# A change to a kernel

A Trainium2 kernel in raw Bass. Each change is traced through the code before it is run; then its result is given, and at the end why.

## The inputs

From the reference program:

~~~python
D_MODEL = 1024
BATCH = 1
SEQ = 256
DEPTH = 2
N_MIXERS = 2
N_HEADS = 16
HEAD_DIM = D_MODEL // N_HEADS
Q_BLOCK = 128
CONV_WIDTH = 31
D_FF = 7 * D_MODEL // 2
N_EXPERTS = 8
TOP_K = 2
EPS = 1e-6
N_EVEN = (DEPTH + 1) // 2
N_ODD = DEPTH // 2
kernel_name = "fox_conformer_moe_hybrid"
_drawn_inputs = setup_inputs
def setup_inputs(seed: int = 0) -> dict:
    key = jax.random.key(seed)
    ks = jax.random.split(key, 32)
    D, F, E, H, W = D_MODEL, D_FF, N_EXPERTS, N_HEADS, CONV_WIDTH
    nrm = lambda k, shape, fan_in: jax.random.normal(k, shape, jnp.float32) * (fan_in ** -0.5)
    gain = lambda k, shape: 1.0 + 0.02 * jax.random.normal(k, shape, jnp.float32)
    bias = lambda k, shape: 0.02 * jax.random.normal(k, shape, jnp.float32)
    return {
        "x": jax.random.normal(ks[0], (BATCH, SEQ, D), jnp.float32),
        "attn_norm": gain(ks[1], (N_EVEN, D)),
        "w_qkv": nrm(ks[2], (N_EVEN, D, 3 * D), D),
        "w_fgate": nrm(ks[3], (N_EVEN, D, H), D),
        "b_fgate": jax.random.uniform(ks[4], (N_EVEN, H), jnp.float32, 1.0, 4.0),
        "w_attn_out": nrm(ks[5], (N_EVEN, D, D), D),
        "conv_norm": gain(ks[6], (N_ODD, D)),
        "w_pw1": nrm(ks[7], (N_ODD, D, 2 * D), D),
        "b_pw1": bias(ks[8], (N_ODD, 2 * D)),
        "w_dw": nrm(ks[9], (N_ODD, W, D), W),
        "b_dw": bias(ks[10], (N_ODD, D)),
        "conv_ln_g": gain(ks[11], (N_ODD, D)),
        "conv_ln_b": bias(ks[12], (N_ODD, D)),
        "w_pw2": nrm(ks[13], (N_ODD, D, D), D),
        "b_pw2": bias(ks[14], (N_ODD, D)),
        "dense_norm": gain(ks[15], (N_EVEN, D)),
        "w_dense_gate": nrm(ks[16], (N_EVEN, D, F), D),
        "w_dense_up": nrm(ks[17], (N_EVEN, D, F), D),
        "w_dense_down": nrm(ks[18], (N_EVEN, F, D), F),
        "moe_norm": gain(ks[19], (N_ODD, D)),
        "w_router": nrm(ks[20], (N_ODD, D, E), D),
        "w_exp_gate": nrm(ks[21], (N_ODD, E, D, F), D),
        "w_exp_up": nrm(ks[22], (N_ODD, E, D, F), D),
        "w_exp_down": nrm(ks[23], (N_ODD, E, F, D), F),
        "final_norm": gain(ks[24], (D,)),
    }
def setup_inputs(seed=0):
    import zlib
    import numpy as np
    out = dict(_drawn_inputs(seed))
    spreads = {}
    factors = {'b_pw1': 3.569, 'conv_ln_b': 2.685, 'final_norm': 2.851}
    for name, (base, spread) in spreads.items():
        noise = np.random.default_rng([zlib.crc32(name.encode()), seed]).standard_normal(out[name].shape)
        drawn = base * np.exp(spread * noise) if base else spread * noise
        out[name] = __import__('jax').numpy.asarray(drawn.astype(out[name].dtype))
    for name, factor in factors.items():
        out[name] = (out[name] * factor).astype(out[name].dtype)
    return out
~~~

## The kernel

This version passes the check below. Parts that the changes do not touch are left out, as marked.

~~~python
from contextlib import ExitStack
import concourse.bass as bass
from concourse import mybir
def build_trunk(nc, x_in, attn_norm, w_qkv, w_fgate, b_fgate, w_attn_out, conv_norm, w_pw1, b_pw1, w_dw, b_dw,
                conv_ln_g, conv_ln_b, w_pw2, b_pw2, dense_norm, w_dense_gate, w_dense_up, w_dense_down,
                moe_norm, w_router, w_exp_gate, w_exp_up, w_exp_down, final_norm, out):
    f32, f32r, i32, u32 = mybir.dt.float32, mybir.dt.float32r, mybir.dt.int32, mybir.dt.uint32
    ALU, ACT, AX = mybir.AluOpType, mybir.ActivationFunctionType, mybir.AxisListType
    P = 128
    _, SEQ, D = x_in.shape
    T = SEQ // P
    KD = D // P
    H = w_fgate.shape[2]
    HD = D // H
    F = w_dense_gate.shape[2]
    E = w_exp_gate.shape[1]
    TAPS = w_dw.shape[1]
    EPS = 1e-6
    NC = 512
    UNIT = 4 * NC
    CH = F // NC
    RAW, SPLIT = 6, 3
    MASKED = -1e30
    CAP = P
    EXTRA = 4
    PASSES = E + EXTRA
    U_QKV = 0
    U_WO = U_QKV + 2 * (3 * D // NC)
    U_DENSE = U_WO + 2 * (D // NC)
    U_PW1 = U_DENSE + 6 * CH
    U_PW2 = U_PW1 + 2 * (2 * D // NC)
    U_EXP = U_PW2 + 2 * (D // NC)
    U_PASS = 6 * CH
    ROUNDS = U_PASS // RAW
    assert U_PASS % RAW == 0 and RAW % SPLIT == 0
    ctx = ExitStack()
    with ctx:
# ... lines 38 to 57 left out
        before = sb("before", [P, P])
# ... lines 59 to 100 left out
        PAD = TAPS - 1
        with ExitStack() as region:
            glu = sb("glu", [P, KD, PAD + SEQ], f32, region)
            sig = sb("sig", [P, 4, SEQ], f32, region)
# ... lines 105 to 108 left out
            var_e = sb("var_e", [P, SEQ], f32, region)
            std = sb("std", [P, SEQ], f32, region)
            rstd = sb("rstd", [P, SEQ], f32, region)
        DIAG = KD * SEQ // P
        diag = sq[:, :, :].rearrange("p c s -> p (c s)").rearrange("p (i m) -> p i m", m=P)
        r_hi = sb("r_hi", [P, T, D], f32r)
        r_lo = sb("r_lo", [P, T, D], f32r)
        rank_d = sb("rank_d", [P, T, P], f32r)
        y_hi = sb("y_hi", [P, D], f32r)
        y_lo = sb("y_lo", [P, D], f32r)
        pick = sb("pick", [P, T, P], f32r)
        put = sb("put", [P, SEQ], f32r)
# ... lines 121 to 136 left out
        sel = sb("sel", [P, EXTRA, E])
        prod = sb("prod", [P, 2, T, EXTRA, E])
        plan_f = sb("plan_f", [P, EXTRA + 1])
        plan = sb("plan", [P, EXTRA + 1], i32)
        comb_r = sb("comb_r", [P, PASSES, T, 2], f32r)
        rank, comb = tables[:, 0], tables[:, 1]
        ps = ctx.enter_context(nc.psum_tensor("ps", [P, 8, NC], f32))
# ... lines 144 to 146 left out
        unit_used = sem("unit_used")
# ... lines 148 to 167 left out
        q_out = sem("q_out")
        k_out = sem("k_out")
# ... lines 170 to 196 left out
        sig_ready = sem("sig_ready")
        glu_ready = sem("glu_ready")
# ... lines 199 to 223 left out
        plan_ready = sem("plan_ready")
        pick_ready = sem("pick_ready")
        put_ready = sem("put_ready")
        gather_mm = sem("gather_mm")
        gather_a = sem("gather_a")
        gather_v = sem("gather_v")
        slot_w_mm = sem("slot_w_mm")
        slot_w_ready = sem("slot_w_ready")
        y_hi_ready = sem("y_hi_ready")
        y_ready = sem("y_ready")
# ... lines 234 to 242 stand in the diff
        EXPERT = dict(tiles=1, gate=0, up=1, y=2)
        SUM = 4
        WD = w_dw.shape[1] * KD
        A_PW1, A_DW, A_G, A_B = 2 * P, 2 * P + 2 * KD, 2 * P + 3 * KD, 2 * P + 4 * KD
        block = ctx.enter_context(nc.Block())
        @block.sync
        def _(sp):
            def load(s, src, r=0):
                if s >= RAW or not isinstance(r, int):
                    sp.wait_ge(split_ready, s - RAW + 1 + RAW * r)
                k = src.shape[0] // P
                sp.dma_start(raw[:, s % RAW, :].rearrange("p (k n) -> p k n", k=k),
                             src.rearrange("(k p) n -> p k n", p=P)).then_inc(raw_in[s % RAW], 16)
            def load_columns(s, w, c, r=0):
                for half in range(2):
                    load(s + half, w[half * D // 2:(half + 1) * D // 2, bass.ds(c * NC, NC)], r)
            def load_swiglu(s, wg, wu, wd, r=0):
                def down(s, c, r):
                    for half in range(2):
                        load(s + half, wd[bass.ds(c * NC + half * (NC // 2), NC // 2), :], r)
                load_columns(s, wg, 0, r)
                load_columns(s + 2, wu, 0, r)
                with sp.Fori(0, CH - 1) as i:
                    load_columns(s + 4, wg, i + 1, r + i)
                    load_columns(s + 6, wu, i + 1, r + i)
                    down(s + 8, i, r + i)
                down(s + 6 * CH - 2, CH - 1, r)
            for t in range(T):
                sp.dma_start(x[:, t, :], x_in[0, t * P:(t + 1) * P, :]).then_inc(x_in_sem[t], 16)
            for c in range(3 * D // NC):
                load_columns(U_QKV + 2 * c, w_qkv[0], c)
            for c in range(D // NC):
                load_columns(U_WO + 2 * c, w_attn_out[0], c)
            load_swiglu(U_DENSE, w_dense_gate[0], w_dense_up[0], w_dense_down[0])
            for g, c in enumerate((0, 2, 1, 3)):
                load_columns(U_PW1 + 2 * g, w_pw1[0], c)
            for c in range(D // NC):
                load_columns(U_PW2 + 2 * c, w_pw2[0], c)
            def load_expert(e, p):
                load_swiglu(U_EXP, w_exp_gate[0, e], w_exp_up[0, e], w_exp_down[0, e], ROUNDS * p)
            with sp.Fori(0, E) as p:
                load_expert(p, p)
            sp.wait_ge(plan_ready, 1)
            extra = sp.value_load(plan[0:1, EXTRA:EXTRA + 1], min_val=0, max_val=EXTRA - 1)
            with sp.If(extra > 0):
# ... lines 288 to 295 stand in the diff
                             rows[:, t, h * NC:(h + 1) * NC]).then_inc(stored, 16)
            sp.wait_ge(stored, 16 * 4)
        @block.gpsimd
        def _(gp):
# ... lines 300 to 305 left out
            for i, row in enumerate((attn_norm[0], dense_norm[0], conv_norm[0])):
# ... lines 307 to 310 left out
            for i, (tile, value) in enumerate((
                    (ones[:, :], 1.0), (mean_w[:, :], 1.0 / D), (upto[:, :], 1.0),
# ... lines 313 to 339 left out
            nc.gpsimd.memset(glu[:, :, 0:PAD], 0.0).then_inc(glu_clear, 1)
# ... lines 341 to 360 left out
        def _(act):
            def high(s, r=0):
                act.wait_ge(raw_in[s % RAW], 16 * (s // RAW + 1) + 16 * r)
                if s >= SPLIT or not isinstance(r, int):
                    act.wait_ge(unit_used, s - SPLIT + 1 + RAW * r)
                nc.scalar.copy(w_hi[:, s % SPLIT, :], raw[:, s % RAW, :]).then_inc(hi_ready, 1)
            def norm_sums(k, order):
                nc.scalar.activation(tick[:, 1:2], tick[:, 0:1], ACT.Sqrt)
                for i, (t, h) in enumerate(order):
# ... lines 370 to 373 left out
                    nc.scalar.activation(rows[:, t, h * NC:(h + 1) * NC], x[:, t, h * NC:(h + 1) * NC], ACT.Square,
# ... lines 375 to 377 left out
            def turned_high(k, bank):
                for g, (t, half) in enumerate(BY_HALF):
                    act.wait_ge(turn_mm, 4 * k + g + 1)
                    nc.scalar.copy(c_hi[:, 4 * half:4 * half + 4, t * P:(t + 1) * P],
                                   ps[:, bank + g, :].rearrange("p (b m) -> p b m", b=4)).then_inc(c_hi_ready, 1)
            def hid_high(q, tiles, up):
                act.wait_ge(hidT_mm, q + 1)
                nc.scalar.copy(h_hi[:, 0:tiles].rearrange("p t b m -> p t (b m)"),
                               ps[:, up:up + tiles, :]).then_inc(h_hi_ready, 1)
            def silu(s, tiles, gate_bank, r):
                act.wait_ge(unit_used, s + 2 + RAW * r)
                nc.scalar.activation(gate[:, 0:tiles, :], ps[:, gate_bank:gate_bank + tiles, :],
                                     ACT.Silu).then_inc(silu_ready, 1)
            def swiglu_first(s, q, L, r=0):
                high(s + 2, r)
                high(s + 3, r)
                silu(s, L["tiles"], L["gate"], r)
                high(s + 4, r)
                high(s + 5, r)
            def swiglu_loop(s, q, L, r=0):
                with act.Fori(0, CH - 1) as i:
                    hid_high(q + i, L["tiles"], L["up"])
                    high(s + 6, r + i)
                    high(s + 7, r + i)
                    silu(s + 4, L["tiles"], L["gate"], r + i)
                    for j in range(8, 12):
                        high(s + j, r + i)
            act.wait_ge(tick_ready, 1)
            norm_sums(0, BY_TILE)
            high(0)
            turned_high(0, 4)
            high(1)
            high(2)
# ... lines 411 to 414 left out
            for g in range(4):
                if g:
                    high(2 * g + 1)
                    high(2 * g + 2)
                if g < 2:
                    act.wait_ge(unit_used, U_QKV + 2 * g + 2)
# ... lines 421 to 423 left out
                    banks = slice(4 * g, 4 * g + 4)
                    nc.scalar.activation(q_even[0:HD, cols, :], ps[0:HD, banks, 0:SEQ], ACT.Copy,
                                         scale=HD ** -0.5)
                    nc.scalar.activation(q_odd[HD:P, cols, :], ps[HD:P, banks, 0:SEQ], ACT.Copy,
                                         scale=HD ** -0.5).then_inc(q_out, 1)
            for s in range(U_QKV + 9, U_QKV + 12):
                high(s)
# ... lines 431 to 434 left out
            for h in range(2):
                act.wait_ge(unit_used, U_QKV + 10 + 2 * h)
                nc.scalar.copy(v_sb[:, :, h * NC:(h + 1) * NC], ps[:, 2 * h:2 * h + 2, :]).then_inc(v_out, 1)
                if h == 0:
                    high(U_WO)
                    high(U_WO + 1)
                else:
                    high(U_WO + 2)
# ... lines 443 to 460 left out
            high(U_WO + 3)
            for s in range(U_WO + 4, U_WO + 6):
                high(s)
            norm_sums(1, BY_HALF)
            turned_high(2, 4)
            swiglu_first(U_DENSE, 0, DENSE)
            swiglu_loop(U_DENSE, 0, DENSE)
            hid_high(CH - 1, T, DENSE["up"])
            high(U_PW1)
            high(U_PW1 + 1)
            norm_sums(2, BY_TILE)
            turned_high(3, 4)
            high(U_PW1 + 2)
            def tap_diagonals(first, count):
                for i in range(first, first + count):
                    c = PE_BLOCKS[i // PE_TAPS]
                    col = (DVE_TAPS + i % PE_TAPS) * KD + c
                    if i >= DIAG:
                        act.wait_ge(diag_used, i - DIAG + 1)
                    nc.scalar.activation(diag[:, i % DIAG, :], ident[:, :], ACT.Copy,
                                         scale=prm_T[:, col:col + 1]).then_inc(diag_ready, 1)
            for j in range(2):
                for i, s in enumerate(range(U_PW1 + 4 * j + 3, U_PW1 + 4 * j + 6)):
                    high(s)
                    if j == 1:
                        tap_diagonals(4 * i, 4)
                act.wait_ge(unit_used, U_PW1 + 4 * j + 4)
                if j == 0:
                    act.wait_ge(prm_ready, 1)
                else:
# ... lines 491 to 497 stand in the diff
            for b in range(1, KD):
                tap_diagonals(b * PE_TAPS, PE_TAPS)
                c = PE_BLOCKS[b - 1]
                if c >= KD // 2:
                    act.wait_ge(diag_used, b * PE_TAPS)
                    nc.scalar.activation(cv[:, c, :], ps[:, c, 0:SEQ], ACT.Identity,
# ... lines 504 to 518 left out
            for s in range(U_PW2 + 3, U_EXP + 2):
                high(s)
# ... lines 521 to 525 left out
            high(U_EXP + 2)
            act.wait_ge(dlt_ready, 1)
            nc.scalar.activation(ex[:, :], dlt[:, :], ACT.Exp).then_inc(ex_ready, 1)
            def gathered(n, quarter, bank):
                act.wait_ge(gather_mm, n)
                dst = c_hi if quarter == 0 else c_lo
# ... lines 532 to 538 stand in the diff
                high(U_EXP + 4, r)
# ... lines 540 to 561 stand in the diff
            chain = [0]
            def link(ins):
                chain[0] += 1
                ins.then_inc(dve_step, 1)
                dve.wait_ge(dve_step, chain[0])
            def low(s, r=0):
                dve.wait_ge(hi_ready, s + 1 + RAW * r)
                nc.vector.tensor_tensor(w_lo[:, s % SPLIT, :], raw[:, s % RAW, :], w_hi[:, s % SPLIT, :],
                                        ALU.subtract).then_inc(split_ready, 1)
            def norm(k, slot, gain_in):
                dve.wait_ge(ss_ready, 4 * (k + 1))
                link(nc.vector.tensor_tensor(ms[:, :], ss[:, :, 0], ss[:, :, 1], ALU.add))
                nc.vector.tensor_scalar(ms[:, :], ms[:, :], 1.0 / D, EPS, ALU.mult, ALU.add).then_inc(ms_ready, 1)
# ... lines 575 to 581 left out
                for t, h in BY_HALF:
                    at = slice(h * NC, (h + 1) * NC)
                    nc.vector.scalar_tensor_tensor(rows[:, t, at], x[:, t, at], rs[:, t:t + 1], bc[:, slot, at],
                                                   ALU.mult, ALU.mult).then_inc(rows_ready, 1)
            def turned_low(k, bank, base):
                for g, (t, half) in enumerate(BY_HALF):
                    dve.wait_ge(c_hi_ready, base + g + 1)
                    nc.vector.tensor_tensor(c_lo[:, 4 * half:4 * half + 4, t * P:(t + 1) * P],
                                            ps[:, bank + g, :].rearrange("p (b m) -> p b m", b=4),
                                            c_hi[:, 4 * half:4 * half + 4, t * P:(t + 1) * P],
                                            ALU.subtract).then_inc(c_ready, 1)
            def add_quarter(t, h, bank):
                nc.vector.tensor_tensor(x[:, t, h * NC:(h + 1) * NC], x[:, t, h * NC:(h + 1) * NC], ps[:, bank, :],
                                        ALU.add).then_inc(x_ready, 1)
            def add_projection(s, h, done):
                if h == 0:
                    dve.wait_ge(unit_used, s + 2)
                    add_quarter(0, 0, 4)
                    add_quarter(1, 0, 5)
                else:
                    dve.wait_ge(bank_done, done)
                    add_quarter(0, 1, 6)
                    dve.wait_ge(unit_used, s + 4)
                    add_quarter(1, 1, 7)
            def hid_low(q, tiles, up):
                dve.wait_ge(h_hi_ready, q + 1)
                nc.vector.tensor_tensor(h_lo[:, 0:tiles].rearrange("p t b m -> p t (b m)"),
                                        ps[:, up:up + tiles, :],
                                        h_hi[:, 0:tiles].rearrange("p t b m -> p t (b m)"),
                                        ALU.subtract).then_inc(h_ready, 1)
            def hidden(s, q, tiles, up, r):
                dve.wait_ge(unit_used, s + 2 + RAW * r)
                dve.wait_ge(silu_ready, q + 1)
                nc.vector.tensor_tensor(hid[:, 0:tiles, :], gate[:, 0:tiles, :], ps[:, up:up + tiles, :],
                                        ALU.mult).then_inc(hid_ready, 1)
            def swiglu_first(s, q, L, r=0):
                for j in range(2, 6):
# ... lines 619 to 630 stand in the diff
            low(0)
            turned_low(0, 4, 0)
            low(1)
            low(2)
# ... lines 635 to 640 left out
            for g in range(5):
                if g:
                    low(2 * g + 1)
                    low(2 * g + 2)
                if g in (2, 3):
# ... lines 646 to 652 stand in the diff
            nc.vector.tensor_copy(narrow[0:2 * H, :], ps[0:2 * H, 4, 0:SEQ]).then_inc(narrow_out, 1)
            low(U_QKV + 11)
            dve.wait_ge(fg_mm, 1)
            dve.wait_ge(small_in[1], 16)
# ... lines 657 to 661 left out
            low(U_WO)
# ... lines 663 to 666 left out
            low(U_WO + 1)
# ... lines 668 to 672 left out
            link(nc.vector.tensor_scalar(narrow[:, :], ps[:, 7, 0:SEQ], -1.0, None, ALU.mult))
            link(nc.vector.tensor_copy(neg_c_hi[:, :], narrow[:, :]))
            nc.vector.tensor_tensor(neg_c_lo[:, :], narrow[:, :], neg_c_hi[:, :], ALU.subtract).then_inc(cT_out, 1)
            low(U_WO + 2)
# ... lines 677 to 693 left out
            for t, h in BY_HALF:
                heads = slice(h * H // 2, (h + 1) * H // 2)
                nc.vector.tensor_tensor(rows[:, t, h * NC:(h + 1) * NC].rearrange("p (h d) -> p h d", d=HD),
# ... lines 697 to 700 left out
            low(U_WO + 3)
            low(U_WO + 4)
            add_projection(U_WO, 0, 0)
            low(U_WO + 5)
# ... lines 705 to 707 left out
            low(U_DENSE + 2)
            dve.wait_ge(prm_mm, 1)
            nc.vector.tensor_copy(prm_T[:, :], ps[:, 4, 0:3 * P]).then_inc(prm_ready, 1)
            for s in range(U_DENSE + 3, U_DENSE + 6):
# ... lines 712 to 718 stand in the diff
                if i < 3:
                    dve.wait_ge(bank_done, 1 + i + 1)
                else:
                    dve.wait_ge(unit_used, U_DENSE + U_PASS)
                add_quarter(t, h, DENSE["y"] + i)
            norm(2, 2, bc_in[2])
            turned_low(3, 4, 12)
            low(U_PW1 + 2)
# ... lines 727 to 729 left out
            def conv_tap(c, tap):
                src = glu[:, c, tap:tap + SEQ]
# ... lines 732 to 741 left out
                if c >= KD // 2 and tap == DVE_TAPS - 1:
# ... lines 743 to 747 left out
            def conv_taps(blocks, first, last):
                for tap in range(first, last):
                    for c in blocks:
                        conv_tap(c, tap)
            for j in range(2):
                for i, s in enumerate(range(U_PW1 + 4 * j + 3, U_PW1 + 4 * j + 6)):
                    low(s)
                    if j == 1:
                        if i == 0:
                            dve.wait_ge(glu_ready, KD // 2)
                        if i < 2:
                            conv_taps(range(KD // 2), 2 * i, 2 * i + 2)
# ... lines 760 to 777 stand in the diff
                two = cv[:, 2 * i:2 * i + 2, :]
                nc.vector.tensor_tensor(two, two, ps[:, 4:5, 0:SEQ].to_broadcast([P, 2, SEQ]),
                                        ALU.subtract).then_inc(dev_ready, 1)
            dve.wait_ge(var_mm, 1)
            nc.vector.tensor_scalar(var_e[:, :], ps[:, 5, 0:SEQ], EPS, None, ALU.add).then_inc(var_ready, 1)
# ... lines 783 to 785 left out
            for i in range(KD // 2):
                two = cv[:, 2 * i:2 * i + 2, :]
                nc.vector.tensor_tensor(two, two, rstd[:, None, :].to_broadcast([P, 2, SEQ]),
# ... lines 789 to 794 left out
            link(nc.vector.tensor_tensor(x[:, :, :], x[:, :, :], bc[:, 2:3, :].to_broadcast([P, T, D]), ALU.add))
            low(U_PW2 + 3)
            low(U_PW2 + 4)
            add_projection(U_PW2, 0, 0)
            low(U_PW2 + 5)
# ... lines 800 to 809 left out
            low(U_EXP + 2)
            dve.wait_ge(narrow_mm, 2)
            nc.vector.tensor_copy(narrow[0:2 * E, :], ps[0:2 * E, 4, 0:SEQ]).then_inc(narrow_out, 1)
# ... lines 813 to 839 left out
            def make_pick(p):
                for t in range(T):
                    ins = nc.vector.tensor_scalar(pick[:, t, :], slot_row[:, :], rank[:, t, bass.ds(p, 1)], None,
                                                  ALU.is_equal)
                ins.then_inc(pick_ready, 1)
# ... lines 845 to 849 left out
            def make_put(p):
                dve.wait_ge(rank_row_mm, p + 1)
                nc.vector.tensor_scalar(put[:, :], ps[:, EXPERT["y"] + 1, 0:SEQ],
                                        slot_col[:, 0:1], None, ALU.is_equal).then_inc(put_ready, 1)
            def gathered(n, quarter, bank):
                dve.wait_ge(gather_mm, n)
                dst = c_hi if quarter == 1 else c_lo
                nc.vector.tensor_copy(dst[:, 4:8, 0:P],
                                      ps[:, bank, :].rearrange("p (b m) -> p b m", b=4)).then_inc(gather_v, 1)
            make_pick(0)
# ... lines 860 to 867 left out
            gathered(3, 1, 1)
            link(nc.vector.tensor_tensor_scan(nth[:, :], ones[:, 0:E], over[:, :], 0.0, ALU.mult, ALU.add))
            for j in range(EXTRA):
                nc.vector.scalar_tensor_tensor(sel[:, j, :], nth[:, :], float(j + 1), over[:, :],
                                               ALU.is_equal, ALU.mult)
            link(nc.vector.tensor_reduce(plan_f[:, EXTRA:EXTRA + 1], over[:, :], AX.X, ALU.add))
            link(nc.vector.tensor_tensor(prod[:, 0, 0], sel[:, :, :], eight[:, None, :].to_broadcast([P, EXTRA, E]),
                                         ALU.mult))
            link(nc.vector.tensor_reduce(plan_f[:, 0:EXTRA], prod[:, 0, 0], AX.X, ALU.add))
            nc.vector.tensor_copy(plan[:, :], plan_f[:, :]).then_inc(plan_ready, 1)
            gathered(4, 3, 3)
            for i in range(2):
                for t in range(T):
                    ins = nc.vector.tensor_tensor(prod[:, i, t], sel[:, :, :],
                                                  tables[:, i, t, None, 0:E].to_broadcast([P, EXTRA, E]), ALU.mult)
            link(ins)
            link(nc.vector.tensor_reduce(tables[:, :, :, E:PASSES], prod[:, :, :, :, :], AX.X, ALU.add))
            nc.vector.tensor_scalar(rank[:, :, E:PASSES], rank[:, :, E:PASSES], -float(CAP), None, ALU.add)
# ... lines 886 to 892 stand in the diff
                hidden(U_EXP + 2, q, 1, EXPERT["up"], r)
# ... lines 894 to 919 stand in the diff
            norm(4, 1, bc_in[4])
        @block.tensor
        def _(pe):
            mm = nc.tensor.matmul
            def moving(dst, hi, lo, s, at, start, stop):
                wh, wl = w_hi[:, s % SPLIT, at:at + NC], w_lo[:, s % SPLIT, at:at + NC]
                mm(dst, hi, wh, start=start, stop=False, skip_group_check=True)
                mm(dst, hi, wl, start=False, stop=False, skip_group_check=True)
                return mm(dst, lo, wh, start=False, stop=stop, skip_group_check=True)
            def turn_rows(k, bank):
                for g, (t, half) in enumerate(BY_HALF):
                    pe.wait_ge(rows_ready, 4 * k + g + 1)
                    for b in range(4):
                        at = (4 * half + b) * P
                        last = nc.tensor.transpose(ps[:, bank + g, b * P:(b + 1) * P], rows[:, t, at:at + P], ident[:, :])
                    last.then_inc(turn_mm, 1)
            def column_unit(s, half, bank, tiles, r=0, tell=False):
                pe.wait_ge(split_ready, s + 1 + RAW * r)
                for t in range(tiles):
                    for k in range(4):
                        kk = 4 * half + k
                        last = moving(ps[:, bank + t, :], c_hi[:, kk, t * P:(t + 1) * P],
                                      c_lo[:, kk, t * P:(t + 1) * P], s, k * NC, kk == 0, kk == KD - 1)
# ... lines 943 to 956 stand in the diff
                return last.then_inc(unit_used, 1)
            def narrow_product(cat, n, cols):
                for k in range(KD):
                    if k % 4 == 0:
                        pe.wait_ge(c_ready, cols + k // 2 + 2)
                    for part in (c_hi, c_lo):
                        last = mm(ps[:, 4, 0:SEQ], cat[:, 2 * n * k:2 * n * k + P], part[:, k, :],
                                  start=k == 0 and part is c_hi, stop=k == KD - 1 and part is c_lo)
                last.then_inc(narrow_mm, 1)
            def narrow_rows(n, bank):
                for t in range(T):
                    for part in range(2):
                        last = mm(ps[:, bank, t * n:(t + 1) * n], narrow[0:2 * n, t * P:(t + 1) * P],
                                  ident[0:2 * n, part * n:(part + 1) * n], start=part == 0, stop=part == 1)
                return last
            def clear(bank, n):
                for b in range(n):
                    last = mm(ps[:, bank + b, :], zero_r[:, 0:P], zero_r[:, :], start=True, stop=False,
                              skip_group_check=True)
                return last
            def gate_products(s, q, L, r=0):
                column_unit(s, 0, L["gate"], L["tiles"], r)
                column_unit(s + 1, 1, L["gate"], L["tiles"], r)
            def up_products(s, q, L, r=0):
                column_unit(s, 0, L["up"], L["tiles"], r)
                column_unit(s + 1, 1, L["up"], L["tiles"], r)
            def down(s, half, L, r=0, stop=False, tell=False):
                pe.wait_ge(split_ready, s + 1 + RAW * r)
                for i, (t, n) in enumerate(BY_TILE[0:2 * L["tiles"]]):
                    for k in range(2):
                        hi, lo = h_hi[:, t, 2 * half + k, :], h_lo[:, t, 2 * half + k, :]
                        last = moving(ps[:, L["y"] + i, :], hi, lo, s, k * D + n * NC, False, stop and k == 1)
                    if tell and i < 2 * L["tiles"] - 1:
                        last.then_inc(bank_done, 1)
                return last.then_inc(unit_used, 1)
            def turn_hidden(q, L):
                pe.wait_ge(hid_ready, q + 1)
                for t in range(L["tiles"]):
                    for b in range(4):
                        last = nc.tensor.transpose(ps[:, L["up"] + t, b * P:(b + 1) * P],
                                                   hid[:, t, b * P:(b + 1) * P], ident[:, :])
                last.then_inc(hidT_mm, 1)
            def swiglu_loop(s, q, L, r=0):
                with pe.Fori(0, CH - 1) as i:
                    gate_products(s + 4, q + 1 + i, L, r + i)
                    pe.wait_ge(h_ready, q + 1 + i)
                    up_products(s + 6, q + 1 + i, L, r + i)
                    down(s + 8, 0, L, r + i)
                    down(s + 9, 1, L, r + i)
                    turn_hidden(q + 1 + i, L)
            pe.wait_ge(consts_ready, 1)
            turn_rows(0, 4)
# ... lines 1009 to 1020 stand in the diff
            pe.wait_ge(small_split, 2)
            narrow_product(wf_cat, H, 0)
            column_unit(U_QKV + 9, 1, 0, T)
            pe.wait_ge(narrow_out, 1)
            narrow_rows(H, 5).then_inc(fg_mm, 1)
            column_unit(U_QKV + 10, 0, 2, T)
            pe.wait_ge(log_f_ready, 1)
            for t in range(T):
                dst = ps[:, 6, t * H:(t + 1) * H]
                for u in range(t):
                    mm(dst, ones[:, :], log_f[:, u, :], start=u == 0, stop=False)
                last = mm(dst, upto[:, :], log_f[:, t, :], start=t == 0, stop=True)
            last.then_inc(c_mm, 1)
            column_unit(U_QKV + 11, 1, 2, T)
# ... lines 1035 to 1040 left out
            def scores(h):
# ... lines 1042 to 1045 left out
                for t in range(T):
                    at = P if t else 0
                    n = (t + 1) * P
                    dst = ps[:, h % 2, at:at + n]
                    mm(dst, q[:, h // 2, t * P:(t + 1) * P], k_T[:, h // 2, 0:n], start=True, stop=False)
                    mm(dst, pick_c, neg_c_hi[:, 0:n], start=False, stop=False)
                    last = mm(dst, pick_c, neg_c_lo[:, 0:n], start=False, stop=True)
# ... lines 1053 to 1061 left out
            def values(h):
                pe.wait_ge(prT_ready, h + 1)
                at = (h * HD) % NC
                for t in range(T):
                    dst = ps[:, 4 + 2 * t + h * HD // NC, at:at + HD]
                    for u in range(t + 1):
                        b = (u + 1) if t else 0
                        last = mm(dst, pr_T[:, h % 2, b * P:(b + 1) * P], v_sb[:, u, h * HD:(h + 1) * HD],
# ... lines 1070 to 1078 left out
            def projection(s, cols):
                for h in range(2):
                    for half in range(2):
                        if h == 0:
                            pe.wait_ge(c_ready, cols + 2 * half + 2)
                        column_unit(s + 2 * h + half, half, 4 + 2 * h, T, tell=h == 1 and half == 1)
# ... lines 1085 to 1088 left out
            column_unit(U_DENSE, 0, DENSE["gate"], T)
            pe.wait_ge(c_ready, 12)
            column_unit(U_DENSE + 1, 1, DENSE["gate"], T)
# ... lines 1092 to 1095 left out
            up_products(U_DENSE + 2, 0, DENSE)
            pe.wait_ge(prm_ready, 1)
            clear(DENSE["y"], 2 * T)
            turn_hidden(0, DENSE)
            swiglu_loop(U_DENSE, 0, DENSE)
            pe.wait_ge(h_ready, CH)
            down(U_DENSE + U_PASS - 2, 0, DENSE)
# ... lines 1103 to 1127 stand in the diff
            for c in range(KD):
                pe.wait_ge(sq_ready, c // 2 + 1)
                last = mm(ps[:, 5, 0:SEQ], mean_w[:, :], sq[:, c, :], start=c == 0, stop=c == KD - 1)
            last.then_inc(var_mm, 1)
# ... lines 1132 to 1146 left out
            def gather(quarter, bank):
                src = r_hi if quarter < 2 else r_lo
                for b in range(4):
                    at = (4 * (quarter % 2) + b) * P
                    for t in range(T):
                        last = mm(ps[:, bank, b * P:(b + 1) * P], src[:, t, at:at + P], pick[:, t, :],
                                  start=t == 0, stop=t == T - 1)
                last.then_inc(gather_mm, 1)
            pe.wait_ge(r_ready, T)
            pe.wait_ge(pick_ready, 1)
            for quarter in (0, 2, 1, 3):
                gather(quarter, quarter)
            def scatter(stop=False):
                for i, (t, h) in enumerate(BY_TILE):
                    dst = ps[:, SUM + i, :]
                    mm(dst, put[:, t * P:(t + 1) * P], y_hi[:, h * NC:(h + 1) * NC], start=False, stop=False,
                       skip_group_check=True)
                    last = mm(dst, put[:, t * P:(t + 1) * P], y_lo[:, h * NC:(h + 1) * NC], start=False,
                              stop=stop, skip_group_check=True)
# ... lines 1166 to 1172 stand in the diff
                pe.wait_ge(gather_v, 2 * p + 2)
                column_unit(U_EXP + 1, 1, EXPERT["gate"], 1, r)
                up_products(U_EXP + 2, q, EXPERT, r)
                pe.wait_ge(y_ready, p + 1)
                pe.wait_ge(comb_ready, 1)
                for t in range(T):
                    last = mm(ps[:, EXPERT["y"], 0:2], pick[:, t, :],
                              comb_r[:, bass.ds(p, 1), t, :].rearrange("p a b -> p (a b)"),
                              start=t == 0, stop=t == T - 1)
                last.then_inc(slot_w_mm, 1)
                scatter().then_inc(scatter_mm, 1)
                pe.wait_ge(rank_d_ready, p + 1)
                mm(ps[:, EXPERT["y"] + 1, 0:SEQ], ones_r[:, :], rank_d[:, :, :].rearrange("p t s -> p (t s)"),
                   start=True, stop=True).then_inc(rank_row_mm, 1)
                turn_hidden(q, EXPERT)
                pe.wait_ge(slot_w_ready, p + 1)
# ... lines 1189 to 1211 stand in the diff
        'conv_ln_g', 'conv_ln_b', 'w_pw2', 'b_pw2', 'dense_norm', 'w_dense_gate', 'w_dense_up', 'w_dense_down',
        'moe_norm', 'w_router', 'w_exp_gate', 'w_exp_up', 'w_exp_down', 'final_norm']
def kernel(**inputs):
    import numpy as _np
# ... lines 1216 to 1228 left out
~~~

## The check

Each version is built for the chip and then run in the instruction-level simulator with its race detector on. The run must end, and the outputs must be finite and agree with the reference within bounds. A version can fail by a data race, a semaphore race, a deadlock, NaN or inf, wrong values, a read of memory that it has not written, or a refusal by the build. The simulator fills memory that was never written with NaN and refuses most reads of bytes that still belong to an earlier tile.

## Change 1, to the kernel above

~~~diff
--- before.py
+++ after.py
@@ -234,9 +234,10 @@
         scatter_mm = sem("scatter_mm")
         moe_mm = sem("moe_mm")
         stored = sem("stored")
-        PE_TAPS = 13
+        PE_TAPS = 14
         DVE_TAPS = TAPS - PE_TAPS
         PE_BLOCKS = (0, 1, 4, 5, 6, 7, 2, 3)
+        CONV_DONE = (4, 5, 0, 1, 2, 3, 6, 7)
         BY_HALF = ((0, 0), (1, 0), (0, 1), (1, 1))
         BY_TILE = ((0, 0), (0, 1), (1, 0), (1, 1))
         DENSE = dict(tiles=T, gate=0, up=2, y=4)
@@ -288,8 +289,6 @@
                 with sp.Fori(0, extra) as j:
                     e = sp.value_load(plan[0:1, bass.ds(j, 1)], min_val=0, max_val=E - 1)
                     load_expert(e, j + E)
-            load_columns(U_EXP, w_exp_gate[0, 0], 0, ROUNDS * (extra + E))
-            load(U_EXP + 2, w_exp_up[0, 0, 0:D // 2, 0:NC], ROUNDS * (extra + E))
             for i, (t, h) in enumerate(BY_HALF):
                 sp.wait_ge(rows_ready, 20 + i + 1)
                 sp.dma_start(out[0, t * P:(t + 1) * P, h * NC:(h + 1) * NC],
@@ -491,7 +490,7 @@
                     act.wait_ge(glu_ready, 4)
                 for c in range(4):
                     ch = A_PW1 + KD + 4 * j + c
-                    nc.scalar.activation(sig[:, c, :], ps[:, 4 + c, 0:SEQ], ACT.Sigmoid,
+                    nc.scalar.activation(sig[:, c, :], ps[:, 4 + c, j * SEQ:(j + 1) * SEQ], ACT.Sigmoid,
                                          bias=prm_T[:, ch:ch + 1]).then_inc(sig_ready, 1)
                 high(U_PW1 + 4 * j + 6)
             tap_diagonals(12, PE_TAPS - 12)
@@ -532,7 +531,7 @@
                 nc.scalar.copy(dst[:, 0:4, 0:P], ps[:, bank, :].rearrange("p (b m) -> p b m", b=4)).then_inc(gather_a, 1)
             gathered(1, 0, 0)
             gathered(2, 2, 2)
-            def expert_pass(p):
+            def expert_pass(p, more=True):
                 r, q = ROUNDS * p, CH + CH * p
                 high(U_EXP + 3, r)
                 silu(U_EXP, 1, EXPERT["gate"], r)
@@ -540,22 +539,25 @@
                 high(U_EXP + 5, r)
                 swiglu_loop(U_EXP, q, EXPERT, r)
                 hid_high(q + CH - 1, 1, EXPERT["up"])
-                gathered(4 * p + 5, 0, 0)
-                high(U_EXP + U_PASS, r)
-                gathered(4 * p + 7, 2, 0)
-                high(U_EXP + U_PASS + 1, r)
+                if more:
+                    gathered(4 * p + 5, 0, 0)
+                    high(U_EXP + U_PASS, r)
+                    gathered(4 * p + 7, 2, 0)
+                    high(U_EXP + U_PASS + 1, r)
                 act.wait_ge(unit_used, U_EXP + U_PASS + RAW * r)
                 act.wait_ge(slot_w_ready, p + 1)
                 nc.scalar.activation(y_hi[:, :], ps[:, 2:4, :].rearrange("p b n -> p (b n)"), ACT.Copy,
                                      scale=slot_w[:, 0:1]).then_inc(y_hi_ready, 1)
-                high(U_EXP + U_PASS + 2, r)
-            with act.Fori(0, E) as p:
-                expert_pass(p)
+                if more:
+                    high(U_EXP + U_PASS + 2, r)
             act.wait_ge(plan_ready, 1)
             extra = act.value_load(plan[0:1, EXTRA:EXTRA + 1], min_val=0, max_val=EXTRA - 1)
+            with act.Fori(0, E - 1) as p:
+                expert_pass(p)
             with act.If(extra > 0):
                 with act.Fori(0, extra) as j:
-                    expert_pass(j + E)
+                    expert_pass(j + (E - 1))
+            expert_pass(extra + (E - 1), more=False)
             norm_sums(4, BY_TILE)
         @block.vector
         def _(dve):
@@ -619,12 +621,13 @@
                     low(s + j, r)
                 hidden(s + 2, q, L["tiles"], L["up"], r)
             def swiglu_loop(s, q, L, r=0):
+                hid_low(q, L["tiles"], L["up"])
                 with dve.Fori(0, CH - 1) as i:
-                    hid_low(q + i, L["tiles"], L["up"])
                     for j in range(6, 10):
                         low(s + j, r + i)
                     hidden(s + 6, q + 1 + i, L["tiles"], L["up"], r + i)
                     low(s + 10, r + i)
+                    hid_low(q + 1 + i, L["tiles"], L["up"])
                     low(s + 11, r + i)
             nc.vector.memset(tick[:, :], 1.0).then_inc(tick_ready, 1)
             norm(0, 0, bc_in[0])
@@ -646,7 +649,7 @@
                     dve.wait_ge(unit_used, U_QKV + 2 * g + 2)
                     banks = slice(4 * (g % 2), 4 * (g % 2) + 4)
                     nc.vector.tensor_copy(k_T[:, 4 * (g - 2):4 * (g - 2) + 4, :],
-                                          ps[:, banks, 0:SEQ]).then_inc(k_out, 1)
+                                          ps[:, banks, SEQ:2 * SEQ]).then_inc(k_out, 1)
             dve.wait_ge(consts_ready, 6)
             nc.vector.tensor_copy(ident_r[:, :], ident[:, :])
             dve.wait_ge(narrow_mm, 1)
@@ -712,7 +715,6 @@
                 low(s)
             hidden(U_DENSE + 2, 0, T, DENSE["up"], 0)
             swiglu_loop(U_DENSE, 0, DENSE)
-            hid_low(CH - 1, T, DENSE["up"])
             low(U_PW1)
             low(U_PW1 + 1)
             for i, (t, h) in enumerate(BY_TILE):
@@ -760,18 +762,23 @@
                 for c in range(4):
                     ch = A_PW1 + 4 * j + c
                     dve.wait_ge(sig_ready, 4 * j + c + 1)
-                    nc.vector.scalar_tensor_tensor(glu[:, 4 * j + c, PAD:PAD + SEQ], ps[:, c, 0:SEQ],
+                    nc.vector.scalar_tensor_tensor(glu[:, 4 * j + c, PAD:PAD + SEQ], ps[:, c, j * SEQ:(j + 1) * SEQ],
                                                    prm_T[:, ch:ch + 1], sig[:, c, :],
                                                    ALU.add, ALU.mult).then_inc(glu_ready, 1)
                 low(U_PW1 + 4 * j + 6)
             conv_taps(range(KD // 2), 4, DVE_TAPS)
             dve.wait_ge(glu_ready, KD)
-            conv_taps((4, 5), 0, DVE_TAPS)
-            conv_taps((6, 7), 0, DVE_TAPS)
-            for c in range(KD // 2):
+            def add_taps(c):
                 dve.wait_ge(diag_used, (PE_BLOCKS.index(c) + 1) * PE_TAPS)
                 dve.wait_ge(conv_step, step_of[c])
                 nc.vector.tensor_tensor(cv[:, c, :], cv[:, c, :], ps[:, c, 0:SEQ], ALU.add).then_inc(conv_out, 1)
+            conv_taps((4, 5), 0, DVE_TAPS)
+            add_taps(0)
+            add_taps(1)
+            conv_taps((6, 7), 0, DVE_TAPS - 3)
+            add_taps(2)
+            add_taps(3)
+            conv_taps((6, 7), DVE_TAPS - 3, DVE_TAPS)
             dve.wait_ge(mean_mm, 1)
             dve.wait_ge(conv_out, KD)
             for i in range(KD // 2):
@@ -886,7 +893,7 @@
             link(nc.vector.tensor_copy(comb_r[:, :, :, 0].rearrange("p e t -> p t e"), comb[:, :, :]))
             nc.vector.tensor_tensor(comb_r[:, :, :, 1].rearrange("p e t -> p t e"), comb[:, :, :],
                                     comb_r[:, :, :, 0].rearrange("p e t -> p t e"), ALU.subtract).then_inc(comb_ready, 1)
-            def expert_pass(p):
+            def expert_pass(p, more=True):
                 r, q = ROUNDS * p, CH + CH * p
                 for s in range(U_EXP + 3, U_EXP + 6):
                     low(s, r)
@@ -894,26 +901,30 @@
                 make_rank_diagonals(p)
                 dve.wait_ge(slot_w_mm, p + 1)
                 nc.vector.tensor_reduce(slot_w[:, 0:1], ps[:, 2, 0:2], AX.X, ALU.add).then_inc(slot_w_ready, 1)
-                make_pick(p + 1)
+                if more:
+                    make_pick(p + 1)
                 dve.wait_ge(scatter_mm, p + 1)
                 make_put(p)
                 swiglu_loop(U_EXP, q, EXPERT, r)
-                hid_low(q + CH - 1, 1, EXPERT["up"])
-                low(U_EXP + U_PASS, r)
-                gathered(4 * p + 6, 1, 1)
-                low(U_EXP + U_PASS + 1, r)
-                gathered(4 * p + 8, 3, 1)
+                if more:
+                    low(U_EXP + U_PASS, r)
+                    gathered(4 * p + 6, 1, 1)
+                    low(U_EXP + U_PASS + 1, r)
+                    gathered(4 * p + 8, 3, 1)
                 dve.wait_ge(y_hi_ready, p + 1)
                 nc.vector.scalar_tensor_tensor(y_lo[:, :], ps[:, 2:4, :].rearrange("p b n -> p (b n)"),
                                                slot_w[:, 0:1], y_hi[:, :], ALU.mult, ALU.subtract)\
                   .then_inc(y_ready, 1)
-                low(U_EXP + U_PASS + 2, r)
-            with dve.Fori(0, E) as p:
+                if more:
+                    low(U_EXP + U_PASS + 2, r)
+            dve.wait_ge(plan_ready, 1)
+            extra = dve.value_load(plan[0:1, EXTRA:EXTRA + 1], min_val=0, max_val=EXTRA - 1)
+            with dve.Fori(0, E - 1) as p:
                 expert_pass(p)
-            extra = dve.value_load(plan[0:1, EXTRA:EXTRA + 1], min_val=0, max_val=EXTRA - 1)
             with dve.If(extra > 0):
                 with dve.Fori(0, extra) as j:
-                    expert_pass(j + E)
+                    expert_pass(j + (E - 1))
+            expert_pass(extra + (E - 1), more=False)
             for i, (t, h) in enumerate(BY_TILE):
                 dve.wait_ge(moe_mm, i + 1)
                 add_quarter(t, h, SUM + i)
@@ -943,14 +954,14 @@
                     if tell and t < tiles - 1:
                         last.then_inc(bank_done, 1)
                 return last.then_inc(unit_used, 1)
-            def feature_unit(s, half, bank):
+            def feature_unit(s, half, bank, at_col):
                 pe.wait_ge(split_ready, s + 1)
                 for k in range(4):
                     kk = 4 * half + k
                     for b in range(4):
                         at = k * NC + b * P
                         wh, wl = w_hi[:, s % SPLIT, at:at + P], w_lo[:, s % SPLIT, at:at + P]
-                        dst = ps[:, bank + b, 0:SEQ]
+                        dst = ps[:, bank + b, at_col:at_col + SEQ]
                         mm(dst, wh, c_hi[:, kk, :], start=kk == 0, stop=False)
                         mm(dst, wh, c_lo[:, kk, :], start=False, stop=False)
                         last = mm(dst, wl, c_hi[:, kk, :], start=False, stop=kk == KD - 1)
@@ -1009,12 +1020,11 @@
             pe.wait_ge(consts_ready, 6)
             pe.wait_ge(gp_step, 15)
             for g in range(4):
-                if g >= 2:
-                    pe.wait_ge(q_out, g - 1)
                 for half in range(2):
                     if g == 0:
                         pe.wait_ge(c_ready, 2 * half + 2)
-                    feature_unit(U_QKV + 2 * g + half, half, 4 * (g % 2))
+                    feature_unit(U_QKV + 2 * g + half, half, 4 * (g % 2), SEQ * (g // 2))
+            pe.wait_ge(q_out, 2)
             pe.wait_ge(k_out, 1)
             column_unit(U_QKV + 8, 0, 0, T)
             pe.wait_ge(k_out, 2)
@@ -1103,25 +1113,20 @@
             down(U_DENSE + U_PASS - 1, 1, DENSE, stop=True, tell=True)
             turn_rows(3, 4)
             for g in range(4):
-                if g == 2:
-                    pe.wait_ge(glu_ready, 4)
-                if g == 3:
-                    pe.wait_ge(sig_ready, 4)
                 for half in range(2):
                     if g == 0:
                         pe.wait_ge(c_ready, 12 + 2 * half + 2)
-                    feature_unit(U_PW1 + 2 * g + half, half, 4 * (g % 2))
-            pe.wait_ge(sig_ready, KD)
+                    feature_unit(U_PW1 + 2 * g + half, half, 4 * (g % 2), SEQ * (g // 2))
+            pe.wait_ge(sig_ready, KD // 2)
             for i in range(KD * PE_TAPS):
                 c, n = PE_BLOCKS[i // PE_TAPS], i % PE_TAPS
                 tap = DVE_TAPS + n
                 if n == 0:
-                    pe.wait_ge(glu_ready, c + 1 if c >= KD // 2 else KD // 2 + c + 1)
+                    pe.wait_ge(glu_ready, max(c + 1, KD // 2))
                 pe.wait_ge(diag_ready, i + 1)
                 mm(ps[:, c, 0:SEQ], diag[:, i % DIAG, :], glu[:, c, tap:tap + SEQ],
                    start=n == 0, stop=n == PE_TAPS - 1).then_inc(diag_used, 1)
-            for i in range(KD):
-                c = (i + KD // 2) % KD
+            for i, c in enumerate(CONV_DONE):
                 pe.wait_ge(conv_out, i + 1)
                 last = mm(ps[:, 4, 0:SEQ], mean_w[:, :], cv[:, c, :], start=i == 0, stop=i == KD - 1)
             last.then_inc(mean_mm, 1)
@@ -1166,7 +1171,7 @@
                     if stop:
                         last.then_inc(moe_mm, 1)
                 return last
-            def expert_pass(p):
+            def expert_pass(p, more=True):
                 r, q = ROUNDS * p, CH + CH * p
                 pe.wait_ge(gather_a, 2 * p + 2)
                 column_unit(U_EXP, 0, EXPERT["gate"], 1, r)
@@ -1189,23 +1194,27 @@
                 pe.wait_ge(put_ready, p + 1)
                 clear(EXPERT["y"], 2)
                 swiglu_loop(U_EXP, q, EXPERT, r)
-                pe.wait_ge(pick_ready, p + 2)
-                gather(0, 0)
+                if more:
+                    pe.wait_ge(pick_ready, p + 2)
+                    gather(0, 0)
                 pe.wait_ge(h_ready, q + CH)
                 down(U_EXP + U_PASS - 2, 0, EXPERT, r)
-                gather(1, 1)
-                pe.wait_ge(gather_a, 2 * p + 3)
-                gather(2, 0)
+                if more:
+                    gather(1, 1)
+                    pe.wait_ge(gather_a, 2 * p + 3)
+                    gather(2, 0)
                 down(U_EXP + U_PASS - 1, 1, EXPERT, r, stop=True)
-                pe.wait_ge(gather_v, 2 * p + 3)
-                gather(3, 1)
-            with pe.Fori(0, E) as p:
-                expert_pass(p)
+                if more:
+                    pe.wait_ge(gather_v, 2 * p + 3)
+                    gather(3, 1)
             pe.wait_ge(plan_ready, 1)
             extra = pe.value_load(plan[0:1, EXTRA:EXTRA + 1], min_val=0, max_val=EXTRA - 1)
+            with pe.Fori(0, E - 1) as p:
+                expert_pass(p)
             with pe.If(extra > 0):
                 with pe.Fori(0, extra) as j:
-                    expert_pass(j + E)
+                    expert_pass(j + (E - 1))
+            expert_pass(extra + (E - 1), more=False)
             pe.wait_ge(y_ready, extra + E + 1)
             scatter(stop=True)
 _INS = ['x', 'attn_norm', 'w_qkv', 'w_fgate', 'b_fgate', 'w_attn_out', 'conv_norm', 'w_pw1', 'b_pw1', 'w_dw', 'b_dw',
~~~

### Trace

1. Hunks in order.
- `PE_TAPS` 13 to 14, so `DVE_TAPS` = 17; new `CONV_DONE`.
- sync: the three trailing dummy loads go.
- act: the sigmoid reads columns `j*SEQ` of banks 4..7.
- act: `expert_pass(more)`; loop of E-1, extras, a peeled last pass; `plan_ready` wait hoisted.
- dve: `hid_low` rotated in `swiglu_loop`; the two trailing calls go.
- dve: `k_T` copy reads columns `SEQ:2*SEQ`.
- dve: glu reads columns `j*SEQ` of banks 0..3; `add_taps` interleaved with `conv_taps`.
- dve: expert passes peeled as on act.
- pe: `feature_unit` gains `at_col`.
- pe QKV: `q_out` waits in the loop go; `q_out >= 2` follows the loop.
- pe PW1: waits `glu_ready 4` and `sig_ready 4` go; `sig_ready` KD becomes KD//2; tap wait becomes `max(c+1, 4)`; mean in `CONV_DONE` order.
- pe: expert passes peeled.

2. QKV layout. g=0 writes banks 0..3, columns 0:256 (units 0, 1); g=1 banks 4..7, columns 0:256 (units 2, 3); g=2 banks 0..3, columns 256:512 (units 4, 5); g=3 banks 4..7, columns 256:512 (units 6, 7). Each output is 256 fp32 inside one 2 KiB bank, so it is legal. `start=kk == 0` on g=2 clears the written-bits of the bank but not the q data, and the q group is already finished. The `k_T` copy waits `unit_used >= 6` and `>= 8` and reads the matching columns. The bytes are disjoint.

3. Is the PE write of unit 4 to banks 0..3 still ordered after act's read of q from those banks? The Trainium skill, page "PSUM — Partial Sum Buffer", states that two engines on one bank and quadrant at once collide even on disjoint columns, so ordering must be by bank. The removed wait was `pe.wait_ge(q_out, g - 1)`. What remains is `pe.wait_ge(split_ready, s + 1)`.
- act order: high(0), high(1), high(2); g=0: wait `unit_used >= 2`, two q activations on banks 0..3; g=1: high(3), high(4), wait `unit_used >= 4`, q activations on banks 4..7; g=2: high(5), high(6).
- Unit 4 needs `split_ready >= 5`, from low(4), which waits `hi_ready >= 5`, from high(4).
- high(4) is issued on act after the g=0 q activations. Its own waits are `raw_in` and `unit_used >= 2`. No wait on `q_out` is printed (lines 421 to 423 are left out).
- Unit 6 needs high(6), issued after the g=1 q activations.
The link is act's queue order alone: the increment of a later copy stands in for the finished reads of an earlier activation. The same skill page calls the ScalarE queue strict FIFO, and two 2048-element copies lie between. In time the overlap is unlikely, yet no semaphore names the read. This stays a weak suspicion. After the loop, `q_out >= 2` and `k_out >= 1` precede `column_unit(U_QKV + 8, 0, 0, T)`, which closes that write.

4. PW1 layout, with U = `U_PW1`: g=0 (units U, U+1) banks 0..3 low columns; g=1 (U+2, U+3) banks 4..7 low; g=2 (U+4, U+5) banks 0..3 high columns; g=3 (U+6, U+7) banks 4..7 high.
- dve j=0: low(U+3), low(U+4), low(U+5), then four glu ops reading `ps[:, c, 0:SEQ]`, c=0..3, each after `sig_ready >= c+1`, then low(U+6).
- act j=0: high(U+3..U+5), wait `unit_used >= U+4`, four sigmoids on banks 4..7, then high(U+6).
- high(U+5) waits `unit_used >= U+3`; low(U+4) and low(U+5) can therefore finish around the end of unit U+3.
- pe: after unit U+3 it goes to unit U+4, whose only wait is `split_ready >= U+5`, already met. The removed line was `pe.wait_ge(glu_ready, 4)`.

5. Is that overlap real? `unit_used` reaches U+4 when unit U+3 ends. At that moment pe begins units U+4 and U+5: 96 matmuls cycling `for b in range(4)` over banks 0..3, all 128 partitions. At the same moment act starts the sigmoids, and dve reads bank 0, 1, 2, 3 as `sig_ready` climbs. dve issued low(U+4) and low(U+5) before the glu reads, so not even queue order holds pe back; dve does not wait for `unit_used >= U+6` either. PE writes to columns 256:512 and VectorE reads of columns 0:256 of the same banks are unordered in both directions and coincide in time. This is a PSUM bank conflict.

6. Unit U+6 on banks 4..7 against the j=0 sigmoids: it needs low(U+6), issued after the glu ops, which waited `sig_ready >= 4`. Ordered through dve's waits.

7. Convolution taps on pe. Waits: `sig_ready >= 4`, then for c=0 `glu_ready >= 4`, `diag_ready >= 1`.
- The tap matmuls write `ps[:, 0, 0:SEQ]`, then bank 1. dve's j=1 glu ops read `ps[:, c, 256:512]`, c=0..3, after `sig_ready >= 5..8`, counted as `glu_ready` 5..8.
- The old wait for c=0 was `glu_ready >= 5`; it is now 4. Diagonals 0..11 are made before act's j=1 sigmoids, so pe writes bank 0 straight after unit U+7, when the j=1 glu read of bank 0 falls due. A second unordered pair on one bank.
- c=1 needs diagonal 14, issued after the sigmoids on act, but nothing ties it to `glu_ready >= 6`. Possible conflict as well.
- c=4 waits `glu_ready >= 5` only; bank 4 was read by the sigmoid counted `sig_ready` 5, which that glu op awaited. Closed. `DIAG` = 16; 112 diagonals, column (17+13)*8+7 = 247 < 256, in range.

8. `conv_out` order. It is incremented by dve (`add_taps`), and for c=4..7 in cut lines; the evacuation there is apparently act's. The pe wait `conv_out >= i+1` assumes order 4, 5, 0, 1, 2, 3, 6, 7. act's evacuation of 4 and 5 follows `diag_used` 42 and 56; `add_taps(0)` needs `diag_used >= 14`, `conv_step >= step_of[0]` and dve order after `conv_taps((4, 5))`. The count 1 may come from block 0 rather than block 4. The deciding lines 504 to 518 and 743 to 747 are left out. A semaphore race is possible here, later than step 5.

9. `hid_low` rotation: q first, then q+1..q+6, seven calls as before. In trip i, `hid_low(q+1+i)` waits `h_hi_ready`; act's `hid_high(q+1+i)` comes after high(s+11), which needs `unit_used` from unit s+8 only. pe's transposes come after `down(s + 9)`, fed by low(s+9), already issued. No cycle. The overwrite of `h_lo` follows `hidT_mm`, hence the down matmuls, which complete in order.

10. Expert passes: p = 0..6, extras 7.., last `extra + 7`; total E+extra, matching sync's loads. The three removed loads match the three skipped high/low calls; skipped gathers match on all three engines. `plan_ready` is raised by dve before its loop, so the hoisted waits are met. The final `y_ready >= extra + E + 1` agrees with `y_ready >= p + 1` at p=0 implying one earlier increment.

11. Ranking. No build refusal shows in the printed lines. The first clear fault is step 5: PE writes and VectorE reads on banks 0..3 with the guarding wait removed, unordered on every schedule; step 3 could show earlier as the same kind, step 7 repeats it. The `conv_out` question comes later and is only possible. The forecast is a data race as a PSUM bank conflict.

Verdict before the run: it fails with a data race (chance of passing: 10 in 100).

### Result

The version failed with a data race.

~~~text
PsumBankConflict: PSUM bank conflict (core 0): DVE READ(ps) and the earlier PE WRITE(ps) both use PSUM bank 0, partitions 0-31, and nothing orders them: the earlier instruction is PE instruction #2147 and engine DVE is only synchronized with PE instructions through #2120.
Prior Instruction I-4295 :  PE Matmult out=[dt.float32@ps_set+256:[[4096, 128], [1, 256]]] in=[dt.float32r@c_hi_set+512:[[2048, 128], [1, 256]], dt.float32r@w_lo_set+5120:[[6144, 128], [1, 128]]] start_tensor_calc=False stop_tensor_calc=False tile_size=(128, 128) tile_position=(0, 0) 
Current Instruction I-1902 : DVE TensorScalarPtr wait:S[sig_ready]>=1 out=[dt.float32@glu_set+30:[[2288, 128], [1, 256]]] in=[dt.float32@ps_set:[[4096, 128], [1, 256]], dt.float32@prm_T_set+256:[[384, 128], [1, 1]], dt.float32@sig_set:[[1024, 128], [1, 256]]] op0=AluOpType.add reverse0=False op1=AluOpType.mult reverse1=False apply_transpose=False is_tensor_scalar_addr=False is_scalar_tensor_tensor=True is_tensor_tensor_scan=False negate_second_output=False  update:S[glu_ready]++1
~~~

## Trying a fix

Step 5 found it: the PE matmul at `ps+256` (#2147, DVE synchronized through #2120) is a g=2 unit, beside the bank 0 `glu` read after `sig_ready` 1. Restore `glu_ready` 4 before g=2; step 7's tap waits need 5 to 8.

~~~diff
--- before.py
+++ after.py
@@ -1114,4 +1114,6 @@
             turn_rows(3, 4)
             for g in range(4):
+                if g == 2:
+                    pe.wait_ge(glu_ready, 4)
                 for half in range(2):
                     if g == 0:
@@ -1123,5 +1125,5 @@
                 tap = DVE_TAPS + n
                 if n == 0:
-                    pe.wait_ge(glu_ready, max(c + 1, KD // 2))
+                    pe.wait_ge(glu_ready, c + 1 if c >= KD // 2 else KD // 2 + c + 1)
                 pe.wait_ge(diag_ready, i + 1)
                 mm(ps[:, c, 0:SEQ], diag[:, i % DIAG, :], glu[:, c, tap:tap + SEQ],
~~~

The first wait puts all four j=0 reads, and the sigmoids they awaited, before units U+4 to U+7. The second puts each j=1 read before taps on its bank. Neither closes a cycle: the first four `glu` operations need no unit past U+3, and the last four need no tap. The main remaining risks are `conv_out` order, likely DVE queue order but resting on left-out lines, and the peeled expert passes, which the first fault hid. Chance of passing: 80 in 100.

The patched version passed the check.

The pass confirms that `glu_ready` 4 before g=2 removes the reported conflict and that neither wait deadlocks; the patched version was not run on a chip. It cures the fault and gives up the overlap of g=2 matmuls with the j=0 `glu` reads. The tap wait was not tested alone. The forecast on `conv_out` rested on left-out lines. At QKV, `pe.wait_ge(q_out, g - 1)` before g=2 and g=3 would name the reads that act's queue order now covers.

## Why change 1 failed

The deciding rule comes from the Trainium skill, "PSUM — Partial Sum Buffer": two engines on one bank and quadrant at once collide even on disjoint columns, so order must be kept by bank and quadrant. Before the change, `pe.wait_ge(glu_ready, 4)` held g=2 behind dve's reads. On a chip an overlap raises `PSUM_COLLISION` and mostly corrupts the read (not run).

The trace in hindsight. Steps 4 and 5 decided it, and they hold: they name the removed wait, the banks and both engines.

Step 3 rested partly on left-out lines; both runs passed that stage with no report, and the patched version leaves it as it was. Step 7's conflict was not reached in the failing run, and the patched version restores the tap waits, so no run shows it alone. Step 8 rested on left-out lines and a guess ("apparently act"); the patched version keeps `CONV_DONE` and drew no report. Step 10 inferred a `y_ready` increment that is not printed; the run ended with the peeled passes in place, which agrees with it.

To carry over. When a change moves a matmul output to other columns of the same PSUM bank and drops a wait, check that a wait, or a chain of waits and queue order, still orders that write against every ScalarE or VectorE read or write of the same bank and quadrant, because disjoint columns there still collide.
